# Transformer block: pooling mixer, top-256 sparse attention, gated MLP

A Trainium2 kernel in raw Bass, and a series of changes to it. Each change is traced through the code, then its result is given.

Each engine runs its own instruction stream, and named semaphores order them; `Count.at` turns a group, trip and index into the count to wait for. The attention phase walks 16 query tiles in nine groups of `STEPS`: while tile i attends to its keys, the index scores of the next tile are, where `top_blocks[g]` is nonzero, searched for a top-256 threshold in 32 rounds. In each round ACT counts the first `n` keys with Sign and DVE counts the rest, so the two engines meet at `pick_step` and `below_rdy`. PE puts scores in banks 2 to 4, transposed probabilities in banks 5 and 6 and weighted values in bank 7; DVE masks the score blocks and ACT takes the exponentials. The projection and pooling phase before it and the chunked MLP after it use the same scheme of waits and increments.

## The inputs

The reference program's inputs, by name, type and shape:

~~~text
x: float32 [1, 2048, 1024]
p: float32 [1, 1, 2048, 256]
positions: int32 [1, 2048]
g_mix_pre: float32 [1, 1024]
w_in: float32 [1, 1024, 1604]
w_pool: float32 [1, 4, 128, 128]
pool_scale: float32 [1, 512]
w_o: float32 [1, 1024, 1024]
g_mix_post: float32 [1, 1024]
g_mlp_pre: float32 [1, 1024]
w_up: float32 [1, 1024, 4096]
w_down: float32 [1, 4096, 1024]
g_mlp_post: float32 [1, 1024]
w_ple_gate: float32 [1, 1024, 1024]
w_ple_proj: float32 [1, 256, 1024]
g_ple_post: float32 [1, 1024]
~~~

## The kernel

This version passes the check below. Parts that the changes do not touch are left out, as marked.

~~~python
from contextlib import ExitStack
import numpy as np
import concourse.bass as bass
from concourse import mybir
P = 128
F32 = mybir.dt.float32
F32R = mybir.dt.float32r
I32 = mybir.dt.int32
ALU = mybir.AluOpType
ACT = mybir.ActivationFunctionType
AX_X = mybir.AxisListType.X
HEAD = 64
Q_HEADS = 8
KV_HEADS = 2
IDX_HEADS = 4
KEEP = 256
WINDOWS = (2, 4, 8, 16)
HALO = 16
ROT_HALF = 8
THETA = 500000.0
EPS = 1e-6
MASKED = -1.0e30
LEAST = -3.0e38
ROUND = 12582912.0
TWO_PI = (6.28125, 1.9340515136718750e-3, 2 * np.pi - 6.28125 - 1.9340515136718750e-3)
PI_SAFE = 3.1415925
TILES = 16
STEPS = [(0, 1, P, 2 * P)] + [(i, 2, P * (i + 2), P * (i + 3)) for i in range(1, TILES - 1, 2)] + [(TILES - 1, 1, TILES * P, 0)]
def blocks_of(keys):
    tiles = keys // P
    n = -(-tiles // 4)
    cuts = [tiles * b // n * P for b in range(n + 1)]
    return [(lo, hi - lo) for lo, hi in zip(cuts, cuts[1:])]
ROUNDS = 32
PICK = 1 + 4 * ROUNDS + 8
ROUND_CUTS = (0, 5, 6, 10, 14, 18, 22, 27, 32, 32, 32)
def counted_by_act(keys):
    return keys // P // 2 * P
class Count:
    def __init__(self, per_group):
        self.per = per_group
        self.before = [sum(per_group[g] * STEPS[g][1] for g in range(n)) for n in range(len(STEPS))]
    def at(self, g, t, k):
        return self.before[g] + t * self.per[g] + k
def hybrid_block(nc, x, p, positions, g_mix_pre, w_in, w_pool, pool_scale, w_o, g_mix_post,
                 g_mlp_pre, w_up, w_down, g_mlp_post, w_ple_gate, w_ple_proj, g_ple_post, out):
    S, D = x.shape[1], x.shape[2]
    T = S // P
    K = D // P
    W_IN = w_in.shape[2]
    FF = w_up.shape[2]
    PLE = p.shape[3]
    KP = PLE // P
    G = len(WINDOWS)
    Z_A, Z_B = 512, 1024
    Z_POOL = W_IN - G * P
    Z_C = Z_POOL - Z_B
    CH = 512
    CT = CH // P
    NCH = S // CH
    FT = FF // P
    QUARTERS = 4
    QF = FT // QUARTERS
    PIECES = 2 * FT
    AHEAD = 3
    ZB = Q_HEADS + IDX_HEADS + 2 * (KV_HEADS + 1)
    NQ = Q_HEADS + IDX_HEADS
    assert (S, D, T, K, FT) == (2048, 1024, 16, 8, 32) and Z_C == HEAD + IDX_HEADS
    h2_dram = nc.dram_tensor("h2_scratch", [S, D], F32, kind="Internal").ap()
    hnT_dram = nc.dram_tensor("hnT_scratch", [P, K, S], F32, kind="Internal").ap()
    q_dram = nc.dram_tensor("q_scratch", [S, NQ * HEAD], F32, kind="Internal").ap()
    pool_dram = nc.dram_tensor("pool_scratch", [P, G, S], F32, kind="Internal").ap()
    with ExitStack() as ctx:
        def alloc(stack):
            return lambda name, shape, dt=F32: stack.enter_context(nc.sbuf_tensor(name, shape, dt))
        def sem(name):
            return ctx.enter_context(nc.semaphore(name))
        bank = ctx.enter_context(nc.psum_tensor("bank", [P, 8, 512], F32))
# ... lines 79 to 282 left out
        UP = ((0, 1), (4, 5))
        DOWN = (((4, 5, 6, 7), (0, 1, 2, 3)), ((0, 1, 2, 3), (4, 5, 6, 7)))
        HN = 4
        KS = K // HN
        def split4(ap):
            return ap.rearrange("p (a b) -> p a b", b=P)
        def rounds_of(part):
            return range(ROUND_CUTS[part], ROUND_CUTS[part + 1])
        def piece_width(p):
            return P if p % (2 * QF) < QF else 512
        def raw_piece(p):
            load = w_raw[:, p // 2 % 2, :]
            if piece_width(p) == P:
                return load.rearrange("p (k f) -> p k f", f=2 * P)[:, :, (p % 2) * P:(p % 2 + 1) * P]
            return load.rearrange("p (a d) -> p a d", d=512)[:, (p % 2) * 2:(p % 2) * 2 + 2, :]
        def over(cols, width):
            return cols.unsqueeze(2).to_broadcast([P, cols.shape[1], width])
        def twice(ap):
            heads = ap.rearrange("p (a d) -> p a d", d=HEAD)
            return heads.unsqueeze(2).to_broadcast([P, heads.shape[1], 2, HEAD])
        block = ctx.enter_context(nc.Block())
        @block.sync
        def _(sp):
            def row_over_partitions(dst, src):
                return sp.dma_start(dst, src.to_broadcast([P, D]))
# ... lines 308 to 313 left out
            def load_x(i, u):
                sp.dma_start(x_in[:, u, :], x_tiles[i]).then_inc(x_ld[u], 16)
            def hold():
                sp.nop(nofuse=True)
# ... lines 318 to 321 left out
            def projection_traffic(i, u, last):
                sp.wait_ge(xn_rdy, i + 1)
                hold()
                if not last:
                    load_x(i + 2, u)
                sp.wait_ge(rot_step, 6 * i + 6)
                hold()
                sp.dma_start(q_dram[bass.ts(i, P), :], zs[:, u, 0:NQ, :].rearrange("p a d -> p (a d)")).then_inc(q_st[u], 16)
                sp.wait_ge(y_ev, i + 1)
                hold()
                sp.dma_start(pool_dram[:, :, bass.ts(i, P)], y_pool[:]).then_inc(pool_st, 16)
# ... lines 333 to 363 left out
            def step_traffic(i, g, first, first_tail=False):
# ... lines 365 to 367 left out
                for e in range(2):
                    heads = q_dram[bass.ts(i, P), 0:Q_HEADS * HEAD].rearrange("p (a d) -> p a d", d=HEAD)
                    sp.dma_start(q_t[:, 0:Q_HEADS, e, :], heads).then_inc(q_ld, 16)
                if top_blocks[g]:
                    for e in range(2):
                        heads = q_dram[bass.ds(P * i + P, P), Q_HEADS * HEAD:].rearrange("p (a d) -> p a d", d=HEAD)
                        sp.dma_start(q_t[:, Q_HEADS:, e, :], heads).then_inc(qi_ld, 16)
                if not first:
                    tail_traffic(i - 1, first_tail)
# ... lines 377 to 430 left out
        def _(pool):
# ... lines 432 to 449 left out
            def inv_root(i, u):
                pool.wait_ge(ms_rdy, i + 1)
                nc.gpsimd.tensor_tensor(rstd[:, u:u + 1], ms[:, u:u + 1], minus_half[:], ALU.pow).then_inc(rstd_rdy, 1)
            MIXER_STEPS = 10
            def mixer(i, first):
# ... lines 455 to 457 left out
                W = HALO + P
                done = [0]
                def link(ins):
                    done[0] += 1
                    ins.then_inc(mixer_step, 1)
                    pool.wait_ge(mixer_step, i * MIXER_STEPS + done[0])
# ... lines 464 to 493 left out
            def tail_roots(i):
                for n in range(2):
                    pool.wait_ge(msB_rdy, 2 * i + n + 1)
                    nc.gpsimd.tensor_tensor(rstdB[:, n:n + 1], msB[:, n:n + 1], minus_half[:],
                                            ALU.pow).then_inc(rstdB_rdy, 1)
            def raise_threshold(g, t):
                pool.wait_ge(pick_step, pick_n.at(g, t, 4 + 4 * ROUNDS))
                nc.gpsimd.tensor_tensor(threshold[:], threshold[:], toggled[:], ALU.add).then_inc(raised, 1)
            for g, (i0, n, _, _) in enumerate(STEPS):
                def attn_step(t):
                    if g > 0:
                        tail_roots(i0 + t - 1)
                    if top_blocks[g]:
                        raise_threshold(g, t)
# ... lines 508 to 520 left out
        def _(act):
            act.wait_ge(turns_rdy, 1)
            nc.scalar.activation(trig[:], turns[:], ACT.Sin).then_inc(trig_rdy, 1)
            def evacuate_z(i, u, stored):
# ... lines 525 to 528 left out
                nc.scalar.activation(zb[:, 0:8, :], bank[:, 2, :].rearrange("p (a d) -> p a d", d=HEAD),
                                     ACT.Copy, scale=HEAD ** -0.5).then_inc(za_ev, 1)
                act.wait_ge(zb_ps, i + 1)
                nc.scalar.copy(zb[:, 12:16, :].rearrange("p (a e) d -> p a e d", e=2), twice(bank[:, 3, 0:128])).then_inc(zb_ev, 1)
# ... lines 533 to 536 left out
                nc.scalar.activation(w_idx[:, i, :], bank[:, 4, HEAD:Z_C], ACT.Copy,
                                     scale=HEAD ** -0.5 * IDX_HEADS ** -0.5).then_inc(zc_ev, 1)
            def evacuate_pool(i, first):
                act.wait_ge(zp_ps, i + 1)
                if not first:
                    act.wait_ge(mixer_step, 10 * i)
                nc.scalar.copy(zp[:, :, HALO:], split4(bank[:, 5, :])).then_inc(zp_ev, 1)
            def evacuate_k(i):
                act.wait_ge(kT_ps, i + 1)
                nc.scalar.copy(k_hi[:, :, bass.ts(i, P)], split4(bank[:, 6, 0:3 * P])).then_inc(k_hi_ev, 1)
            act.wait_ge(setup_step, 4 + ROT_HALF + G)
            def step(i, u, x_round, stored, first=False, last=False):
                if not first:
                    evacuate_k(i - 1)
                if not last:
                    act.wait_ge(xT_ps, i + 1)
                    act.wait_ge(x_ld[1 - u], x_round)
                    nc.scalar.activation(xn[:], x_in[:, 1 - u, :], ACT.Square, scale=float(D) ** -0.5,
                                         accum_out=ss[:, 1 - u:2 - u]).then_inc(ss_rdy, 1)
                evacuate_z(i, u, stored)
                evacuate_pool(i, first)
            act.wait_ge(x_ld[0], 16)
            nc.scalar.activation(xn[:], x_in[:, 0, :], ACT.Square, scale=float(D) ** -0.5,
                                 accum_out=ss[:, 0:1]).then_inc(ss_rdy, 1)
            step(0, 0, 16, None, first=True)
            step(1, 1, 32, None)
            with act.Fori(0, (T - 4) // 2) as ii:
                step(2 * ii + 2, 0, 16 * ii + 32, 16 * ii + 16)
                step(2 * ii + 3, 1, 16 * ii + 48, 16 * ii + 16)
            step(T - 2, 0, 8 * T, 8 * T - 16)
            step(T - 1, 1, None, 8 * T - 16, last=True)
            evacuate_k(T - 1)
            def split_queries(i, indexer):
                if indexer:
                    act.wait_ge(qiT_ps, i)
                    nc.scalar.copy(q_parts[:, Q_HEADS:, :], split4(bank[:, 2, :])).then_inc(qi_hi, 1)
                act.wait_ge(qT_ps, i + 1)
                for n in range(2):
                    nc.scalar.copy(q_parts[:, 4 * n:4 * n + 4, :], split4(bank[:, 5 + n, :])).then_inc(q_hi, 1)
            def idx_relu(g, t):
                n = 0
                for o, w in blocks_of(STEPS[g][3]):
                    for h in range(IDX_HEADS):
                        act.wait_ge(idx_ps, idx_n.at(g, t, n + 1))
                        if n >= 2:
                            act.wait_ge(score_step, score_n.at(g, t, n - 1))
                        nc.scalar.activation(relu[:, n % 2, 0:w], bank[:, n % 2, 0:w], ACT.Relu).then_inc(relu_rdy, 1)
                        n += 1
            def count_below(g, t, rounds):
                if not top_blocks[g]:
                    return
                n = counted_by_act(STEPS[g][3])
                for k in rounds:
                    act.wait_ge(pick_step, pick_n.at(g, t, 1 + 4 * k))
                    if k > 0:
                        act.wait_ge(below_rdy, round_n.at(g, t, k))
                    nc.scalar.activation(relu[:].rearrange("p a b -> p (a b)")[:, 0:n], score[:, 0:n], ACT.Sign, scale=-1.0,
                                         bias=threshold[:].bitcast(F32), accum_out=below[:]).then_inc(below_rdy, 1)
            def evacuate_oT(i):
                act.wait_ge(oT_ps, i + 1)
                nc.scalar.copy(mixT_t[:, 0:4, :], split4(bank[:, 5, :])).then_inc(mixT_rdy, 1)
            def tail_sums(i):
                for n in range(2):
                    act.wait_ge(wo_ps, i + 1)
                    nc.scalar.activation(hn2_t[:, n * 512:(n + 1) * 512], bank[:, n, :], ACT.Square,
                                         scale=float(D) ** -0.5, accum_out=ssB[:, n:n + 1]).then_inc(ssB_rdy, 1)
            def tail_norm(i):
                act.wait_ge(h2_step, 3 * i + 3)
                nc.scalar.activation(hn2_t[:], h2_t[:], ACT.Square, scale=float(D) ** -0.5,
                                     accum_out=ssB[:, 2:3]).then_inc(ssB_rdy, 1)
            def exp(g, i, h):
                act.wait_ge(negmax_rdy, Q_HEADS * i + h + 1)
                span = probs[:, h % 3, 0:STEPS[g][2]]
                nc.scalar.activation(span, span, ACT.Exp, bias=neg_max[:, h:h + 1],
                                     accum_out=denom[:, h:h + 1]).then_inc(exp_rdy, 1)
            def attend(g, t, i):
                blks = blocks_of(STEPS[g][2])
                nb = len(blks)
                for h in range(Q_HEADS):
                    rounds = rounds_of(2 + h)
                    for b, (o, w) in enumerate(blks):
                        m = h * nb + b
                        act.wait_ge(pT_ps, head_n.at(g, t, m + 1))
                        if m >= 2:
                            act.wait_ge(pv_ps, head_n.at(g, t, m - 1))
                        nc.scalar.copy(probsT[:, m % 2, 0:w], bank[:, 5 + m % 2, 0:w]).then_inc(pT_ev, 1)
                        if b == min(1, nb - 1) and h + 1 < Q_HEADS:
                            exp(g, i, h + 1)
                        if b >= 1 or nb == 1:
                            parts, part = max(nb - 1, 1), max(b - 1, 0)
                            count_below(g, t, rounds[len(rounds) * part // parts:len(rounds) * (part + 1) // parts])
                    if h == 0 and g > 0:
                        tail_norm(i - 1)
            def attn_step(g, t, i):
                split_queries(i, top_blocks[g] > 0)
                if top_blocks[g]:
                    idx_relu(g, t)
                if g > 0:
                    evacuate_oT(i - 1)
                exp(g, i, 0)
                count_below(g, t, rounds_of(0))
                if g > 0:
                    tail_sums(i - 1)
                count_below(g, t, rounds_of(1))
                attend(g, t, i)
            for g, (i0, n, _, _) in enumerate(STEPS):
                if g < 2 or n == 1:
                    for t in range(n):
                        attn_step(g, t, i0 + t)
                else:
                    with act.Fori(0, n) as t:
                        attn_step(g, t, i0 + t)
# ... lines 649 to 651 left out
            def mlp_chunk(c, first):
                def split(p):
                    if p >= PIECES:
                        return
                    act.wait_ge(raw_ld[p // 2 % 2], 16 * (PIECES // 4 * c + p // 4 + 1))
                    if p >= 4 or not first:
                        act.wait_ge(piece_used, PIECES * c + p - 3)
                    nc.scalar.copy(w_hi[:, p % 4, :].rearrange("p (k f) -> p k f", f=piece_width(p)), raw_piece(p)).then_inc(w_hi_rdy, 1)
# ... lines 660 to 669 left out
                for q in range(QUARTERS):
                    for f in range(QF):
                        split(2 * QF * q + f + AHEAD)
                        F = QF * q + f
# ... lines 674 to 687 left out
                for a in range(CT):
# ... lines 689 to 694 left out
                    for n in range(2):
                        act.wait_ge(ge_rdy, 2 * i + n + 1)
                        nc.scalar.activation(junk[:, n * 512:(n + 1) * 512], sig[:, n * 512:(n + 1) * 512], ACT.Square,
                                             scale=float(D) ** -0.5, accum_out=ssC[:, CT + n:CT + n + 1]).then_inc(ssC_rdy, 1)
                    act.wait_ge(out_step, 2 * i + 2)
                    act.dma_start(out[0, bass.ts(i, P), :], out_t[:]).then_inc(out_st, 16)
# ... lines 701 to 704 left out
        def _(dve):
# ... lines 706 to 708 left out
            def link(ins):
                done[0] += 1
                ins.then_inc(rot_setup, 1)
                dve.wait_ge(rot_setup, done[0])
# ... lines 713 to 727 left out
            def norm(i, u):
                dve.wait_ge(ss_rdy, i + 1)
                nc.vector.tensor_scalar(ms[:, u:u + 1], ss[:, u:u + 1], EPS, None, ALU.add).then_inc(ms_rdy, 1)
                dve.wait_ge(rstd_rdy, i + 1)
                nc.vector.tensor_scalar(xn[:], x_in[:, u, :], rstd[:, u:u + 1], None, ALU.mult).then_inc(xn_rdy, 1)
            def evacuate_hnT(i):
                dve.wait_ge(xT_ps, i + 1)
                for n in range(2):
                    nc.vector.tensor_tensor(hnT[:, 4 * n:4 * n + 4, :], split4(bank[:, n, :]),
                                            over(g_pre_col[:, 4 * n:4 * n + 4], P), ALU.mult).then_inc(hnT_rdy, 1)
            def evacuate_k(i):
                dve.wait_ge(k_hi_ev, i + 1)
                cols = bass.ts(i, P)
                nc.vector.tensor_tensor(k_lo[:, :, cols], split4(bank[:, 6, 0:3 * P]), k_hi[:, :, cols].bitcast(F32),
                                        ALU.subtract).then_inc(k_lo_ev, 1)
            def evacuate_y(i):
                dve.wait_ge(y_ps, i + 1)
                dve.wait_ge(pool_st, 16 * i)
                nc.vector.tensor_tensor(y_pool[:], split4(bank[:, 0, :]), over(pool_scale_col[:], P), ALU.mult).then_inc(y_ev, 1)
            def rope(i, u):
                dve.wait_ge(za_ev, i + 1)
                dve.wait_ge(zb_ev, 3 * i + 3)
                dve.wait_ge(zc_ev, 2 * i + 2)
                zb = zs[:, u, :, :]
                x1, x2 = zb[:, :, 0:ROT_HALF], zb[:, :, ROT_HALF:2 * ROT_HALF]
                sin, cos = (trig[:, n, i, :].unsqueeze(1).to_broadcast([P, ZB, ROT_HALF]) for n in range(2))
                for n, (a, b) in enumerate(((x1, cos), (x2, sin), (x2, cos), (x1, sin))):
                    nc.vector.tensor_tensor(rot[:, n], a, b, ALU.mult).then_inc(rot_step, 1)
                dve.wait_ge(rot_step, 6 * i + 4)
                nc.vector.tensor_tensor(x1, rot[:, 0], rot[:, 1], ALU.subtract).then_inc(rot_step, 1)
                nc.vector.tensor_tensor(x2, rot[:, 2], rot[:, 3], ALU.add).then_inc(rot_step, 1)
            def step(i, u, first, last):
                evacuate_hnT(i)
                if not first:
                    evacuate_k(i - 1)
                    evacuate_y(i - 1)
                if not last:
                    norm(i + 1, 1 - u)
                rope(i, u)
# ... lines 767 to 774 left out
            step(T - 1, 1, False, True)
            evacuate_k(T - 1)
            evacuate_y(T - 1)
            def weigh_scores(g, t, i):
                keys = STEPS[g][3]
                n = 0
                for o, w in blocks_of(keys):
                    for h in range(IDX_HEADS):
                        dve.wait_ge(relu_rdy, idx_n.at(g, t, n + 1))
                        dst, wh = score[:, o:o + w], w_idx[:, i, h:h + 1]
                        if h == 0:
                            nc.vector.tensor_scalar(dst, relu[:, n % 2, 0:w], wh, None, ALU.mult).then_inc(score_step, 1)
                        else:
                            dve.wait_ge(score_step, score_n.at(g, t, n))
                            nc.vector.scalar_tensor_tensor(out=dst, in0=relu[:, n % 2, 0:w], scalar=wh, in1=dst,
                                                           op0=ALU.mult, op1=ALU.add).then_inc(score_step, 1)
                        n += 1
                dve.wait_ge(score_step, score_n.at(g, t, n))
                last = score[:, keys - 2 * P:keys]
                nc.vector.tensor_tensor(last, last, causal[:, bass.ds(P - P * t, 2 * P)], ALU.add).then_inc(score_step, 1)
                dve.wait_ge(score_step, score_n.at(g, t, n + 1))
            def search(g, t, rounds):
                if not top_blocks[g]:
                    return
                keys = STEPS[g][3]
                n = counted_by_act(keys)
                limit = threshold[:].bitcast(F32)
                def at(k):
                    return pick_n.at(g, t, k)
                for k in rounds:
                    if k == 0:
                        nc.vector.memset(threshold[:], 0).then_inc(pick_step, 1)
                    dve.wait_ge(pick_step, at(1 + 4 * k))
                    if k > 0:
                        nc.vector.tensor_scalar(next_tried[:], threshold[:], 2 ** (31 - k) // 2, None,
                                                ALU.bitwise_xor).then_inc(pick_step, 1)
                    nc.vector.tensor_scalar(work[:, n:keys], score[:, n:keys], limit, n / 2 - KEEP, ALU.is_ge, ALU.add,
                                            accum_out=at_least[:]).then_inc(pick_step, 1)
                    dve.wait_ge(pick_step, at(2 + 4 * k + (k > 0)))
                    dve.wait_ge(below_rdy, round_n.at(g, t, k + 1))
                    nc.vector.scalar_tensor_tensor(out=too_few[:], in0=below[:], scalar=0.5, in1=at_least[:],
                                                   op0=ALU.mult, op1=ALU.is_gt).then_inc(pick_step, 1)
                    dve.wait_ge(pick_step, at(3 + 4 * k + (k > 0)))
                    if k == 0:
                        nc.vector.tensor_scalar(flip[:], too_few[:], -1.0, None, ALU.mult).then_inc(pick_step, 1)
                        dve.wait_ge(pick_step, at(4))
                        nc.vector.tensor_scalar(threshold[:], flip[:], 1 << 30, None, ALU.bitwise_xor).then_inc(pick_step, 1)
                    else:
                        nc.vector.scalar_tensor_tensor(out=threshold[:], in0=too_few[:], scalar=31 - k, in1=next_tried[:],
                                                       op0=ALU.logical_shift_left, op1=ALU.bitwise_xor).then_inc(pick_step, 1)
            def settle(g, t):
                keys = STEPS[g][3]
                dve.wait_ge(pick_step, pick_n.at(g, t, 1 + 4 * ROUNDS))
                nc.vector.tensor_scalar(work[:, 0:keys], score[:, 0:keys], threshold[:].bitcast(F32), 0.0, ALU.is_gt, ALU.add,
                                        accum_out=above[:]).then_inc(pick_step, 1)
                nc.vector.tensor_scalar(next_up[:], flip[:], 2.0, 1.0, ALU.mult, ALU.add).then_inc(pick_step, 1)
                dve.wait_ge(pick_step, pick_n.at(g, t, 3 + 4 * ROUNDS))
                nc.vector.scalar_tensor_tensor(out=toggled[:], in0=above[:], scalar=float(KEEP), in1=next_up[:],
                                               op0=ALU.is_ge, op1=ALU.mult).then_inc(pick_step, 1)
            def select(g, t):
                keys = STEPS[g][3]
                base = 4 + 4 * ROUNDS
                limit = threshold[:].bitcast(F32)
                dve.wait_ge(raised, raised_n.at(g, t, 1))
                nc.vector.tensor_scalar(work[:, 0:keys], score[:, 0:keys], limit, 0.0, ALU.is_gt, ALU.add,
                                        accum_out=above[:]).then_inc(pick_step, 1)
                dve.wait_ge(pick_step, pick_n.at(g, t, base + 1))
                nc.vector.tensor_scalar(work[:, 0:keys], score[:, 0:keys], limit, None, ALU.is_equal).then_inc(pick_step, 1)
                dve.wait_ge(pick_step, pick_n.at(g, t, base + 2))
                nc.vector.tensor_tensor_scan(kept[:, 0:keys], work[:, 0:keys], work[:, 0:keys], above[:],
                                             ALU.add, ALU.max).then_inc(pick_step, 1)
                dve.wait_ge(pick_step, pick_n.at(g, t, base + 3))
                nc.vector.scalar_tensor_tensor(out=work[:, 0:keys], in0=kept[:, 0:keys], scalar=float(KEEP), in1=work[:, 0:keys],
                                               op0=ALU.is_gt, op1=ALU.mult).then_inc(pick_step, 1)
            def write_mask(g, t):
                keys = STEPS[g][3]
                base = 8 + 4 * ROUNDS
                dve.wait_ge(pick_step, pick_n.at(g, t, base))
                nc.vector.scalar_tensor_tensor(out=work[:, 0:keys], in0=score[:, 0:keys], scalar=threshold[:].bitcast(F32),
                                               in1=work[:, 0:keys], op0=ALU.is_lt, op1=ALU.add).then_inc(pick_step, 1)
                dve.wait_ge(pick_step, pick_n.at(g, t, base + 1))
                nc.vector.tensor_scalar(mask[:, 0:keys], work[:, 0:keys], MASKED, None, ALU.mult).then_inc(mask_rdy, 1)
            def residual(i):
                dve.wait_ge(ssB_rdy, 3 * i + 2)
                nc.vector.tensor_scalar(msB[:, 0:1], ssB[:, 0:1], ssB[:, 1:2], EPS, ALU.add, ALU.add).then_inc(msB_rdy, 1)
                dve.wait_ge(rstdB_rdy, 2 * i + 1)
                dve.wait_ge(h2_st, 16 * i)
                for n in range(2):
                    cols = slice(n * 512, (n + 1) * 512)
                    nc.vector.scalar_tensor_tensor(out=h2_t[:, cols], in0=bank[:, n, :], scalar=rstdB[:, 0:1],
                                                   in1=g_post_row[:, cols], op0=ALU.mult, op1=ALU.mult).then_inc(h2_step, 1)
                dve.wait_ge(h2_step, 3 * i + 2)
                dve.wait_ge(tail_ld, 32 * i + 32)
                nc.vector.tensor_tensor(h2_t[:], h2_t[:], x_t[:], ALU.add).then_inc(h2_step, 1)
            def normalise(i):
                dve.wait_ge(ssB_rdy, 3 * i + 3)
                nc.vector.tensor_scalar(msB[:, 1:2], ssB[:, 2:3], EPS, None, ALU.add).then_inc(msB_rdy, 1)
                dve.wait_ge(rstdB_rdy, 2 * i + 2)
                nc.vector.tensor_scalar(hn2_t[:], h2_t[:], rstdB[:, 1:2], None, ALU.mult).then_inc(hn2_rdy, 1)
            def evacuate_hn2T(i):
                dve.wait_ge(hn2T_ps, i + 1)
                dve.wait_ge(hn2T_st, 16 * i)
                for n in range(2):
                    nc.vector.tensor_tensor(hn2T_t[:, 4 * n:4 * n + 4, :], split4(bank[:, n, :]),
                                            over(g_mlp_col[:, 4 * n:4 * n + 4], P), ALU.mult).then_inc(hn2T_rdy, 1)
            def mask_head(g, t, i, h):
                blks = blocks_of(STEPS[g][2])
                nb = len(blks)
                dve.wait_ge(pT_ps, head_n.at(g, t, max(h - 2, 0) * nb))
                for b, (o, w) in enumerate(blks):
                    m = h * nb + b
                    dve.wait_ge(s_ps, head_n.at(g, t, m + 1))
                    dve.nop(nofuse=True)
                    nc.vector.tensor_tensor_reduce(out=probs[:, h % 3, o:o + w], in0=bank[:, 2 + m % 3, 0:w],
                                                   in1=mask[:, o:o + w], scale=1.0, scalar=LEAST, op0=ALU.add,
                                                   op1=ALU.max, accum_out=block_max[:, h % 2, b:b + 1]).then_inc(masked_s, 1)
                dve.wait_ge(masked_s, head_n.at(g, t, (h + 1) * nb))
                nc.vector.tensor_reduce(neg_max[:, h:h + 1], block_max[:, h % 2, 0:nb], AX_X, ALU.max,
                                        negate=True).then_inc(negmax_rdy, 1)
            def outputs(g, t, i):
                dve.wait_ge(pv_ps, head_n.at(g, t, head_n.per[g]))
                nc.vector.reciprocal(inv_denom[:], denom[:]).then_inc(invden_rdy, 1)
                dve.wait_ge(invden_rdy, i + 1)
                nc.vector.tensor_tensor(o_sb[:], bank[:, 7, :].rearrange("p (h d) -> p h d", d=HEAD),
                                        over(inv_denom[:], HEAD), ALU.mult).then_inc(o_rdy, 1)
            def split_queries(i, indexer):
                low = slice(P // 2, P)
                if indexer:
                    dve.wait_ge(qi_hi, i)
                    part = q_parts[low, Q_HEADS:, :]
                    nc.vector.tensor_tensor(part, split4(bank[low, 2, :]), part.bitcast(F32), ALU.subtract).then_inc(qi_lo, 1)
                dve.wait_ge(q_hi, 2 * i + 2)
                for n in range(2):
                    part = q_parts[low, 4 * n:4 * n + 4, :]
                    nc.vector.tensor_tensor(part, split4(bank[low, 5 + n, :]), part.bitcast(F32), ALU.subtract).then_inc(q_lo, 1)
            def attn_step(g, t, i):
                picking = top_blocks[g] > 0
                split_queries(i, picking)
                if picking:
                    weigh_scores(g, t, i + 1)
                mask_head(g, t, i, 0)
                mask_head(g, t, i, 1)
                search(g, t, rounds_of(0))
                if g > 0:
                    residual(i - 1)
                search(g, t, rounds_of(1))
                for h in range(Q_HEADS):
                    if h + 2 < Q_HEADS:
                        mask_head(g, t, i, h + 2)
                    if picking and h == Q_HEADS - 2:
                        settle(g, t)
                        select(g, t)
                    if h == 2 and g > 0:
                        evacuate_hn2T(i - 1)
                    search(g, t, rounds_of(2 + h))
                    if h == 0 and g > 0:
                        normalise(i - 1)
                if picking:
                    write_mask(g, t)
                elif STEPS[g][3]:
                    nc.vector.tensor_copy(mask[:, 0:2 * P], causal[:, 0:2 * P]).then_inc(mask_rdy, 1)
                outputs(g, t, i)
            dve.wait_ge(mixer_step, 10 * T)
            dve.wait_ge(const_rdy, sum(WINDOWS) - G + 2)
            dve.wait_ge(q_st[0], 8 * T)
            dve.wait_ge(q_st[1], 8 * T)
            dve.wait_ge(pool_st, 16 * T)
            dve.wait_ge(wo_ld, 16 * (K + 1))
            nc.vector.memset(mask[:], MASKED).then_inc(mask_rdy, 1)
            dve.wait_ge(mask_rdy, 1)
            nc.vector.tensor_copy(mask[:, 0:P], causal[:, P:2 * P]).then_inc(mask_rdy, 1)
            dve.wait_ge(mask_rdy, 2)
            for g, (i0, n, _, _) in enumerate(STEPS):
                if g < 2 or n == 1:
                    for t in range(n):
                        attn_step(g, t, i0 + t)
                        dve.wait_ge(mask_rdy, min(i0 + t + 3, T + 1))
                else:
                    with dve.Fori(0, n) as t:
                        attn_step(g, t, i0 + t)
# ... lines 955 to 960 left out
            def mlp_chunk(c, first):
                def split(p):
                    if p >= PIECES:
                        return
                    dve.wait_ge(w_hi_rdy, PIECES * c + p + 1)
                    out_p, hi_p = (w[:, p % 4, :].rearrange("p (k f) -> p k f", f=piece_width(p)) for w in (w_lo, w_hi))
                    nc.vector.tensor_tensor(out_p, raw_piece(p), hi_p.bitcast(F32), ALU.subtract).then_inc(w_lo_rdy, 1)
                def evacuate_down(q, half):
                    dve.wait_ge(piece_used, PIECES * c + 2 * QF * q + QF + QF // 2 * (half + 1))
                    before = 2 * CT * (QUARTERS * c + q) + CT * half
                    if q > 0:
                        dve.wait_ge(down_ev, before - CT)
                    for a in range(CT):
                        dst, src = y[:, a, 512 * half:512 * (half + 1)], bank[:, DOWN[q % 2][half][a], :]
                        if q == 0:
                            nc.vector.tensor_copy(dst, src).then_inc(down_ev, 1)
                        else:
                            nc.vector.tensor_tensor(dst, dst, src, ALU.add).then_inc(down_ev, 1)
                split(0)
# ... lines 980 to 984 left out
                for p in range(1, AHEAD):
                    split(p)
                if not first:
                    dve.wait_ge(out_st, 16 * CT * c)
                for q in range(QUARTERS):
                    for f in range(QF):
# ... lines 991 to 993 left out
                        F = QF * q + f
# ... lines 995 to 1005 left out
                for a in range(CT):
                    i = CT * c + a
                    dve.wait_ge(ssC_rdy, 3 * CT * c + a + 1)
                    nc.vector.tensor_scalar(msC[:, a:a + 1], ssC[:, a:a + 1], EPS, None, ALU.add).then_inc(msC_rdy, 1)
                for a in range(CT):
                    i = CT * c + a
# ... lines 1012 to 1039 left out
        def _(pe):
            pe.wait_ge(const_rdy, sum(WINDOWS) - G + 2)
            pe.wait_ge(small_ld, 16 * 5)
            def transposes(banks, src, done_sem):
                for n, b in enumerate(banks):
                    for a in range(4):
                        k = 4 * n + a
                        last = nc.tensor.transpose(bank[:, b, a * P:(a + 1) * P], src[:, k * P:(k + 1) * P], ident[:])
                last.then_inc(done_sem, 1)
            def transpose_x(i, first):
                pe.wait_ge(xn_rdy, i + 1)
                if not first:
                    pe.wait_ge(y_ev, i - 1)
                transposes((0, 1), xn, xT_ps)
            def transpose_k(i, u):
                pe.wait_ge(rot_step, 6 * i + 6)
                pe.wait_ge(k_lo_ev, i)
                for n in range(3):
                    last = nc.tensor.transpose(bank[:, 6, n * P:(n + 1) * P],
                                               zs[:, u, 12 + 2 * n:14 + 2 * n, :].rearrange("p a d -> p (a d)"), ident[:])
                last.then_inc(kT_ps, 1)
            def pool_product(i):
                pe.wait_ge(mixer_step, 10 * i + 9)
                for g in range(G):
                    last = nc.tensor.matmul(bank[:, 0, g * P:(g + 1) * P], w_pool_sb[:, g, :], r_pool[:, g, :],
                                            start=True, stop=True)
                last.then_inc(y_ps, 1)
# ... lines 1067 to 1081 left out
            def step(i, u, first):
                transpose_x(i, first)
                if not first:
                    transpose_k(i - 1, 1 - u)
                pe.wait_ge(hnT_rdy, 2 * i + 2)
                if not first:
                    pool_product(i - 1)
                project(i)
# ... lines 1090 to 1112 left out
            def exact_product(dst, q, key, o, w):
                nc.tensor.matmul(dst, q_parts[:, q, :], k_hi[:, key, o:o + w], start=True, stop=False)
                return nc.tensor.matmul(dst, q_parts[:, q, :], k_lo[:, key, o:o + w], start=False, stop=True)
            def index(g, t, i):
                pe.wait_ge(qi_lo, i)
                pe.wait_ge(hn2T_rdy, 2 * i - 2)
                n = 0
                for o, w in blocks_of(STEPS[g][3]):
                    for h in range(IDX_HEADS):
                        if n >= 2:
                            pe.wait_ge(relu_rdy, idx_n.at(g, t, n - 1))
                        exact_product(bank[:, n % 2, 0:w], Q_HEADS + h, 2, o, w).then_inc(idx_ps, 1)
                        n += 1
                pe.wait_ge(relu_rdy, idx_n.at(g, t, n))
            def output_projection(i):
                pe.wait_ge(o_rdy, i + 1)
                transposes((5,), o_sb[:].rearrange("p h d -> p (h d)"), oT_ps)
                pe.wait_ge(mixT_rdy, i + 1)
                pe.wait_ge(hn2T_rdy, 2 * i)
                pe.wait_ge(tail_ld, 32 * i + 32)
                for n in range(2):
                    for k in range(K):
                        last = nc.tensor.matmul(bank[:, n, :], mixT_t[:, k, :], wo_sb[:, k, n * 512:(n + 1) * 512],
                                                start=(k == 0), stop=(k == K - 1))
                last.then_inc(wo_ps, 1)
            def transpose_hn2(i):
                pe.wait_ge(hn2_rdy, i + 1)
                transposes((0, 1), hn2_t, hn2T_ps)
            def scores(g, t, h, early=None):
                blks = blocks_of(STEPS[g][2])
                if h >= Q_HEADS:
                    return
                for b, (o, w) in enumerate(blks):
                    if early is not None and early != (b < 3):
                        continue
                    m = h * len(blks) + b
                    if m >= 3:
                        pe.wait_ge(masked_s, head_n.at(g, t, m - 2))
                    exact_product(bank[:, 2 + m % 3, 0:w], h, h // (Q_HEADS // KV_HEADS), o, w).then_inc(s_ps, 1)
            def attend(g, t, i):
                keys = STEPS[g][2]
                blks = blocks_of(keys)
                nb = len(blks)
                def weigh(h, b):
                    o, w = blks[b]
                    m = h * nb + b
                    kv = h // (Q_HEADS // KV_HEADS)
                    pe.wait_ge(pT_ev, head_n.at(g, t, m + 1))
                    for a in range(w // P):
                        kt = o // P + a
                        last = nc.tensor.matmul(bank[:, 7, h * HEAD:(h + 1) * HEAD], probsT[:, m % 2, a * P:(a + 1) * P],
                                                values[:, kt, HEAD * kv:HEAD * (kv + 1)],
                                                start=(kt == 0), stop=(kt == keys // P - 1))
                    last.then_inc(pv_ps, 1)
                for h in range(Q_HEADS):
                    for b, (o, w) in enumerate(blks):
                        if b == 0:
                            pe.wait_ge(exp_rdy, Q_HEADS * i + h + 1)
                        m = h * nb + b
                        if m >= 2:
                            pe.wait_ge(pT_ev, head_n.at(g, t, m - 1))
                        for a in range(w // P):
                            last = nc.tensor.transpose(bank[:, 5 + m % 2, a * P:(a + 1) * P],
                                                       probs[:, h % 3, o + a * P:o + (a + 1) * P], ident[:])
                        last.then_inc(pT_ps, 1)
                        if b == 0:
                            scores(g, t, h + 2, early=False)
# ... lines 1180 to 1185 left out
            def attn_step(g, t, i):
                turn_queries(i, top_blocks[g] > 0)
                if top_blocks[g]:
                    index(g, t, i)
                pe.wait_ge(q_lo, 2 * i + 2)
                scores(g, t, 0)
                scores(g, t, 1)
                if g > 0:
                    output_projection(i - 1)
                scores(g, t, 2, early=True)
                attend(g, t, i)
# ... lines 1197 to 1206 left out
            def split_product(dst, lhs, rhs, first, last):
                for n, (a, b) in enumerate(((0, 0), (0, 1), (1, 0))):
                    ins = nc.tensor.matmul(dst, lhs[a], rhs[b], start=(first and n == 0), stop=(last and n == 2))
                return ins
# ... lines 1211 to 1271 left out
_INS = ["x", "p", "positions", "g_mix_pre", "w_in", "w_pool", "pool_scale", "w_o", "g_mix_post",
        "g_mlp_pre", "w_up", "w_down", "g_mlp_post", "w_ple_gate", "w_ple_proj", "g_ple_post"]
def kernel(**inputs):
# ... lines 1275 to 1278 left out
    for name in _INS:
        a = np.ascontiguousarray(inputs[name])
        arrays[f"in_{name}"] = a
        args.append(nc.dram_tensor(f"in_{name}", a.shape, mybir.dt.from_np(a.dtype), kind="ExternalInput").ap())
    shape = arrays["in_x"].shape
    args.append(nc.dram_tensor("out_h", shape, F32, kind="ExternalOutput").ap())
# ... lines 1285 to 1288 left out
~~~

## The check

Each version is built for the chip and then run in the instruction-level simulator with its race detector on. The run must end, and the outputs must be finite and agree with the reference within bounds. A version can fail by a data race (a PSUM bank conflict among them), a semaphore race, a deadlock, NaN or inf, wrong values, a read of memory that it has not written, or a refusal by the build. The simulator fills memory that was never written with NaN and refuses most reads of bytes that still belong to an earlier tile.

## Change 1, to the kernel above

~~~diff
--- before.py
+++ after.py
@@ -35,7 +35,7 @@
 PICK = 1 + 4 * ROUNDS + 8
 ROUND_CUTS = (0, 5, 6, 10, 14, 18, 22, 27, 32, 32, 32)
 def counted_by_act(keys):
-    return keys // P // 2 * P
+    return -(-keys // P * 9 // 16) * P
 class Count:
     def __init__(self, per_group):
         self.per = per_group
@@ -590,7 +590,7 @@
                     act.wait_ge(pick_step, pick_n.at(g, t, 1 + 4 * k))
                     if k > 0:
                         act.wait_ge(below_rdy, round_n.at(g, t, k))
-                    nc.scalar.activation(relu[:].rearrange("p a b -> p (a b)")[:, 0:n], score[:, 0:n], ACT.Sign, scale=-1.0,
+                    nc.scalar.activation(kept[:, 0:n], score[:, 0:n], ACT.Sign, scale=-1.0,
                                          bias=threshold[:].bitcast(F32), accum_out=below[:]).then_inc(below_rdy, 1)
             def evacuate_oT(i):
                 act.wait_ge(oT_ps, i + 1)
@@ -793,8 +793,10 @@
                 last = score[:, keys - 2 * P:keys]
                 nc.vector.tensor_tensor(last, last, causal[:, bass.ds(P - P * t, 2 * P)], ALU.add).then_inc(score_step, 1)
                 dve.wait_ge(score_step, score_n.at(g, t, n + 1))
-            def search(g, t, rounds):
+            def search(g, t, rounds, beside=None):
                 if not top_blocks[g]:
+                    if beside is not None:
+                        mask_head(g, t, *beside)
                     return
                 keys = STEPS[g][3]
                 n = counted_by_act(keys)
@@ -810,6 +812,9 @@
                                                 ALU.bitwise_xor).then_inc(pick_step, 1)
                     nc.vector.tensor_scalar(work[:, n:keys], score[:, n:keys], limit, n / 2 - KEEP, ALU.is_ge, ALU.add,
                                             accum_out=at_least[:]).then_inc(pick_step, 1)
+                    if beside is not None:
+                        n_b, part = len(blocks_of(STEPS[g][2])), k - rounds[0]
+                        mask_head(g, t, *beside, range(n_b * part // len(rounds), n_b * (part + 1) // len(rounds)))
                     dve.wait_ge(pick_step, at(2 + 4 * k + (k > 0)))
                     dve.wait_ge(below_rdy, round_n.at(g, t, k + 1))
                     nc.vector.scalar_tensor_tensor(out=too_few[:], in0=below[:], scalar=0.5, in1=at_least[:],
@@ -877,20 +882,25 @@
                 for n in range(2):
                     nc.vector.tensor_tensor(hn2T_t[:, 4 * n:4 * n + 4, :], split4(bank[:, n, :]),
                                             over(g_mlp_col[:, 4 * n:4 * n + 4], P), ALU.mult).then_inc(hn2T_rdy, 1)
-            def mask_head(g, t, i, h):
+            def mask_head(g, t, i, h, which=range(4)):
                 blks = blocks_of(STEPS[g][2])
                 nb = len(blks)
-                dve.wait_ge(pT_ps, head_n.at(g, t, max(h - 2, 0) * nb))
-                for b, (o, w) in enumerate(blks):
+                if 0 in which:
+                    dve.wait_ge(pT_ps, head_n.at(g, t, max(h - 2, 0) * nb))
+                for b in which:
+                    if b >= nb:
+                        continue
+                    o, w = blks[b]
                     m = h * nb + b
                     dve.wait_ge(s_ps, head_n.at(g, t, m + 1))
                     dve.nop(nofuse=True)
                     nc.vector.tensor_tensor_reduce(out=probs[:, h % 3, o:o + w], in0=bank[:, 2 + m % 3, 0:w],
                                                    in1=mask[:, o:o + w], scale=1.0, scalar=LEAST, op0=ALU.add,
                                                    op1=ALU.max, accum_out=block_max[:, h % 2, b:b + 1]).then_inc(masked_s, 1)
-                dve.wait_ge(masked_s, head_n.at(g, t, (h + 1) * nb))
-                nc.vector.tensor_reduce(neg_max[:, h:h + 1], block_max[:, h % 2, 0:nb], AX_X, ALU.max,
-                                        negate=True).then_inc(negmax_rdy, 1)
+                if nb - 1 in which:
+                    dve.wait_ge(masked_s, head_n.at(g, t, (h + 1) * nb))
+                    nc.vector.tensor_reduce(neg_max[:, h:h + 1], block_max[:, h % 2, 0:nb], AX_X, ALU.max,
+                                            negate=True).then_inc(negmax_rdy, 1)
             def outputs(g, t, i):
                 dve.wait_ge(pv_ps, head_n.at(g, t, head_n.per[g]))
                 nc.vector.reciprocal(inv_denom[:], denom[:]).then_inc(invden_rdy, 1)
@@ -919,14 +929,12 @@
                     residual(i - 1)
                 search(g, t, rounds_of(1))
                 for h in range(Q_HEADS):
-                    if h + 2 < Q_HEADS:
-                        mask_head(g, t, i, h + 2)
                     if picking and h == Q_HEADS - 2:
                         settle(g, t)
                         select(g, t)
                     if h == 2 and g > 0:
                         evacuate_hn2T(i - 1)
-                    search(g, t, rounds_of(2 + h))
+                    search(g, t, rounds_of(2 + h), (i, h + 2) if h + 2 < Q_HEADS else None)
                     if h == 0 and g > 0:
                         normalise(i - 1)
                 if picking:
~~~

The change raises ACT's share of the counted keys to nine sixteenths rounded up, writes the Sign output to `kept`, and spreads `mask_head` blocks over `search` rounds by rounded-down cuts. Two things are to be checked: whether each `masked_s` count that PE needs before ACT can finish a round precedes DVE's `below_rdy` wait for that round, and whether `kept` is free for each Sign write.

In PE's `attend`, `scores(g, t, h + 2, early=False)` stands between the transposes of head h's blocks 0 and 1. With four blocks it scores block 3 of head h + 2, m = 4(h + 2) + 3, and first waits for `masked_s` at m - 2, which counts block 0 of that head. With more than one block, ACT counts head h's first round only at `b >= 1`, after `pT_ps` for block 1.

Four rounds give cuts 0, 1, 2, 3, 4, so block 0 falls in the first round. At h = 4, `rounds_of(6)` is 22 to 26, and the cuts are 0, 0, 1, 2, 3, 4: round 22 masks nothing. Group 6 has 13 key tiles, four blocks. DVE waits at `below_rdy` for round 22; ACT waits for `pT_ps` 18 of the step; PE, ahead of those transposes, waits for `masked_s` 25 with 24 given; the 25th belongs to round 23. The circle is closed.

`kept` is free: `select` reads it before the next step's memset lets ACT start, and all 32 `below_rdy` counts precede the scan. The step still stops at round 22.

Verdict: it deadlocks.

Result: the version deadlocked.

~~~text
DeadlockException: Deadlock detected!
simulate(): machine quiescent with 42 timeline(s) still parked — deadlock:
  core 0 I-11502: parked on SemWait { wait: SyncWait { sync_type: semaphore, id: 148, ant_name: Some("below_rdy"), wait_mode: sem_ge_reg, wait_value: None, wait_reg: Some("DVE_tmp_11499") }, receive_overhead_ns: 7 }
  core 0 I-11504: parked on DeviceAcquire { device: Engine { engine: DVE, component: WAIT_STAGE }, role: OTHER, parts: DeviceParts { mask: 65535, mode: 0 } }
  core 0 I-1355: parked on SemWait { wait: SyncWait { sync_type: semaphore, id: 147, ant_name: Some("pick_step"), wait_mode: sem_ge_reg, wait_value: None, wait_reg: Some("Pool_tmp_1352") }, receive_overhead_ns: 35 }
[cut]
~~~

## Change 2, to the kernel above

This one passes the check and is taken as given; a later change starts from it.

~~~diff
--- before.py
+++ after.py
@@ -590,7 +590,7 @@
                     act.wait_ge(pick_step, pick_n.at(g, t, 1 + 4 * k))
                     if k > 0:
                         act.wait_ge(below_rdy, round_n.at(g, t, k))
-                    nc.scalar.activation(relu[:].rearrange("p a b -> p (a b)")[:, 0:n], score[:, 0:n], ACT.Sign, scale=-1.0,
+                    nc.scalar.activation(kept[:, 0:n], score[:, 0:n], ACT.Sign, scale=-1.0,
                                          bias=threshold[:].bitcast(F32), accum_out=below[:]).then_inc(below_rdy, 1)
             def evacuate_oT(i):
                 act.wait_ge(oT_ps, i + 1)
@@ -793,8 +793,10 @@
                 last = score[:, keys - 2 * P:keys]
                 nc.vector.tensor_tensor(last, last, causal[:, bass.ds(P - P * t, 2 * P)], ALU.add).then_inc(score_step, 1)
                 dve.wait_ge(score_step, score_n.at(g, t, n + 1))
-            def search(g, t, rounds):
+            def search(g, t, rounds, beside=None):
                 if not top_blocks[g]:
+                    if beside is not None:
+                        mask_head(g, t, *beside)
                     return
                 keys = STEPS[g][3]
                 n = counted_by_act(keys)
@@ -810,6 +812,9 @@
                                                 ALU.bitwise_xor).then_inc(pick_step, 1)
                     nc.vector.tensor_scalar(work[:, n:keys], score[:, n:keys], limit, n / 2 - KEEP, ALU.is_ge, ALU.add,
                                             accum_out=at_least[:]).then_inc(pick_step, 1)
+                    if beside is not None:
+                        n_b, part = len(blocks_of(STEPS[g][2])), k - rounds[0]
+                        mask_head(g, t, *beside, range(-(-n_b * part // len(rounds)), -(-n_b * (part + 1) // len(rounds))))
                     dve.wait_ge(pick_step, at(2 + 4 * k + (k > 0)))
                     dve.wait_ge(below_rdy, round_n.at(g, t, k + 1))
                     nc.vector.scalar_tensor_tensor(out=too_few[:], in0=below[:], scalar=0.5, in1=at_least[:],
@@ -877,20 +882,25 @@
                 for n in range(2):
                     nc.vector.tensor_tensor(hn2T_t[:, 4 * n:4 * n + 4, :], split4(bank[:, n, :]),
                                             over(g_mlp_col[:, 4 * n:4 * n + 4], P), ALU.mult).then_inc(hn2T_rdy, 1)
-            def mask_head(g, t, i, h):
+            def mask_head(g, t, i, h, which=range(4)):
                 blks = blocks_of(STEPS[g][2])
                 nb = len(blks)
-                dve.wait_ge(pT_ps, head_n.at(g, t, max(h - 2, 0) * nb))
-                for b, (o, w) in enumerate(blks):
+                if 0 in which:
+                    dve.wait_ge(pT_ps, head_n.at(g, t, max(h - 2, 0) * nb))
+                for b in which:
+                    if b >= nb:
+                        continue
+                    o, w = blks[b]
                     m = h * nb + b
                     dve.wait_ge(s_ps, head_n.at(g, t, m + 1))
                     dve.nop(nofuse=True)
                     nc.vector.tensor_tensor_reduce(out=probs[:, h % 3, o:o + w], in0=bank[:, 2 + m % 3, 0:w],
                                                    in1=mask[:, o:o + w], scale=1.0, scalar=LEAST, op0=ALU.add,
                                                    op1=ALU.max, accum_out=block_max[:, h % 2, b:b + 1]).then_inc(masked_s, 1)
-                dve.wait_ge(masked_s, head_n.at(g, t, (h + 1) * nb))
-                nc.vector.tensor_reduce(neg_max[:, h:h + 1], block_max[:, h % 2, 0:nb], AX_X, ALU.max,
-                                        negate=True).then_inc(negmax_rdy, 1)
+                if nb - 1 in which:
+                    dve.wait_ge(masked_s, head_n.at(g, t, (h + 1) * nb))
+                    nc.vector.tensor_reduce(neg_max[:, h:h + 1], block_max[:, h % 2, 0:nb], AX_X, ALU.max,
+                                            negate=True).then_inc(negmax_rdy, 1)
             def outputs(g, t, i):
                 dve.wait_ge(pv_ps, head_n.at(g, t, head_n.per[g]))
                 nc.vector.reciprocal(inv_denom[:], denom[:]).then_inc(invden_rdy, 1)
@@ -919,14 +929,12 @@
                     residual(i - 1)
                 search(g, t, rounds_of(1))
                 for h in range(Q_HEADS):
-                    if h + 2 < Q_HEADS:
-                        mask_head(g, t, i, h + 2)
                     if picking and h == Q_HEADS - 2:
                         settle(g, t)
                         select(g, t)
                     if h == 2 and g > 0:
                         evacuate_hn2T(i - 1)
-                    search(g, t, rounds_of(2 + h))
+                    search(g, t, rounds_of(2 + h), (i, h + 2) if h + 2 < Q_HEADS else None)
                     if h == 0 and g > 0:
                         normalise(i - 1)
                 if picking:
~~~

## Change 3, on top of change 2

~~~diff
--- before.py
+++ after.py
@@ -35,7 +35,7 @@
 PICK = 1 + 4 * ROUNDS + 8
 ROUND_CUTS = (0, 5, 6, 10, 14, 18, 22, 27, 32, 32, 32)
 def counted_by_act(keys):
-    return keys // P // 2 * P
+    return -(-keys // P * 9 // 16) * P
 class Count:
     def __init__(self, per_group):
         self.per = per_group
~~~

The change makes `counted_by_act` return nine sixteenths of the key tiles, rounded up, in place of half rounded down. Two things are to be checked: whether ACT's longer Sign span fits `kept` and touches it only while DVE is not using it, and whether `below` and `at_least`, with the offset `n / 2 - KEEP`, together still count every key once.

The picking groups have 4, 6, up to 16 key tiles, so `n` becomes 3, 4, 5, 6, 7, 8, 9 tiles. The scan in `select` writes `kept[:, 0:keys]`, 2048 columns in group 7, so a span of at most 1152 fits. A step makes 137 `pick_step` increments: 129 in `search`, 3 in `settle`, 4 in `select`, 1 in `write_mask`. ACT's round 0 waits for the first increment of its own step, hence after the 136th of the step before, the last read of `kept`. DVE waits for all 32 `below_rdy` counts before it issues the scan. None of these counts contains `n`.

`count_below` reads `score[:, 0:n]` and `search` reads `score[:, n:keys]`, both with `n` from the same function; the tail keeps 1 to 7 tiles. Half of `below` is n/2 - greater - equal/2, and `at_least` is the tail's count plus n/2 - KEEP. The n/2 cancels, so the test is KEEP > greater + equal/2 + tail for any split. A half-weighted tie can leave the threshold one step low, which `toggled` makes good when `above` reaches 256.

Verdict: it passes the check.

Result: the version passed the check.

## Change 4, on top of change 3

~~~diff
--- before.py
+++ after.py
@@ -929,12 +929,14 @@
                     residual(i - 1)
                 search(g, t, rounds_of(1))
                 for h in range(Q_HEADS):
+                    if h + 2 < Q_HEADS:
+                        mask_head(g, t, i, h + 2)
                     if picking and h == Q_HEADS - 2:
                         settle(g, t)
                         select(g, t)
                     if h == 2 and g > 0:
                         evacuate_hn2T(i - 1)
-                    search(g, t, rounds_of(2 + h), (i, h + 2) if h + 2 < Q_HEADS else None)
+                    search(g, t, rounds_of(2 + h))
                     if h == 0 and g > 0:
                         normalise(i - 1)
                 if picking:
~~~

The change issues `mask_head` for head `h + 2` whole, ahead of `settle`, `evacuate_hn2T` and `search`, and passes no `beside` argument. Two things are to be checked: whether the `s_ps` counts that whole-head masking waits for can arrive before DVE starts that head's `search` rounds, and whether `kept` holds ACT's Sign span without overlapping its use in `select`.

`mask_head` for head h + 2 waits for `s_ps` block by block, and block m of `scores` waits for `masked_s` at m - 2, three blocks back, which DVE has always masked first. With four blocks, block 3 of head h + 2 is issued after head h's block 0 transposes. Those wait for `exp_rdy` of head h and, from head 1 on, for `pT_ev` at 4h - 1, head h - 1's block 2. ACT makes both in head h - 1, or ahead of round 0 for head 0's exponential, and DVE has already finished that head's rounds. No round of head h is needed. The loop body is then line for line the printed kernel's, and without `beside` each of the heads 2 to 7 is masked once, also where `search` returns at once.

ACT's Sign span is at most 9 tiles, 1152 columns, and the scan writes `kept` over 2048 in group 7. `select` runs at h = 6, after round 31 has waited for `below_rdy` 32. Its read is increment 136 of 137 of `pick_step`, and ACT's next round 0 needs the following step's memset. The spans share columns but never at the same time.

Verdict: it passes the check.

Result: the version passed the check.

## Change 5, to the kernel above

~~~diff
--- before.py
+++ after.py
@@ -590,7 +590,7 @@
                     act.wait_ge(pick_step, pick_n.at(g, t, 1 + 4 * k))
                     if k > 0:
                         act.wait_ge(below_rdy, round_n.at(g, t, k))
-                    nc.scalar.activation(relu[:].rearrange("p a b -> p (a b)")[:, 0:n], score[:, 0:n], ACT.Sign, scale=-1.0,
+                    nc.scalar.activation(kept[:, 0:n], score[:, 0:n], ACT.Sign, scale=-1.0,
                                          bias=threshold[:].bitcast(F32), accum_out=below[:]).then_inc(below_rdy, 1)
             def evacuate_oT(i):
                 act.wait_ge(oT_ps, i + 1)
~~~

The change writes the elementwise output of ACT's Sign activation in `count_below` to `kept` instead of `relu`. Two things are to be checked: whether the `pick_step` wait places each Sign write after the previous step's last read of `kept` in `select`, and whether the `below_rdy` waits place every Sign write before the scan that writes `kept` in the same step.

A picking step adds 137 to `pick_step`, the value of `PICK`: one memset, four increments in each of 32 rounds, three in `settle`, four in `select`, one in `write_mask`. The last read of `kept` is the `scalar_tensor_tensor` of `select`, number 136. DVE waits for 136 and 137 inside `write_mask`, and only a later step issues the next memset. ACT's round 0 waits for `pick_n.at(g, t, 1)`, one past all earlier steps, so that read has finished. The Trainium skill's PSUM page states that an update attached to an engine instruction fires on its completion.

Each Sign adds one to `below_rdy` and, from round 1 on, waits for the previous one, so the writes to `kept` follow one another. `ROUND_CUTS` ends the rounds at h = 5, and round 31 waits for `round_n.at(g, t, 32)`. DVE issues `select` at h = 6, behind that wait, so the scan starts after all 32 writes. It rewrites `kept[:, 0:keys]` whole, which also shows that the Sign span, half the keys, fits; nothing reads the Sign values.

Verdict: it passes the check.

Result: the version passed the check.
